# A change to a kernel

A Trainium2 kernel in raw Bass. Each change is traced through the code before it is run; then its result is given, and at the end why.

## The inputs

From the reference program:

~~~python
D_MODEL = 1024
BATCH = 1
SEQ = 256
DEPTH = 2
N_MIXERS = 2
N_A_LAYERS = (DEPTH + N_MIXERS - 1) // N_MIXERS
N_B_LAYERS = DEPTH // N_MIXERS
ATTN_HEAD_DIM = 128
ATTN_HEADS = D_MODEL // ATTN_HEAD_DIM
MOBA_BLOCK = 256
MOBA_TOPK = 3
Q_CHUNK = 128
ROPE_THETA = 10000.0
SSM_EXPAND = 2
SSM_D_INNER = SSM_EXPAND * D_MODEL
SSM_HEAD_DIM = 64
SSM_HEADS = SSM_D_INNER // SSM_HEAD_DIM
SSM_GROUPS = 8
SSM_HEADS_PER_GROUP = SSM_HEADS // SSM_GROUPS
SSM_STATE = 128
SSM_CONV = 4
SSM_CHUNK = 128
SSM_CONV_DIM = SSM_D_INNER + 2 * SSM_GROUPS * SSM_STATE
SSM_IN_DIM = SSM_D_INNER + SSM_CONV_DIM + SSM_HEADS
D_FF = 2816
EPS = 1e-6
DEPTH_2 = 1
HG_HEADS = 8
HG_DK = 128
HG_DV = D_MODEL // HG_HEADS
HG_CHUNK = 64
RET_HEADS = 8
RET_DV = D_MODEL // RET_HEADS
RET_DK = RET_DV // 2
RET_CHUNK = 128
ROPE_BASE = 10000.0
HG_Q = HG_HEADS * HG_DK
HG_V = HG_HEADS * HG_DV
RET_Q = RET_HEADS * RET_DK
RET_V = RET_HEADS * RET_DV
D_IN = sum(SPLITS)
_drawn_inputs = setup_inputs
def setup_inputs(seed=0):
    out = dict(first_inputs(seed))
    for name, value in second_inputs(seed + 1).items():
        if name != "x":
            out[name + "_2"] = value
    return out
def setup_inputs(seed=0):
    import zlib
    import numpy as np
    out = dict(_drawn_inputs(seed))
    spreads = {}
    factors = {'attn_q_norm': 4.641,
     'attn_k_norm': 5.414,
     'ssm_conv_b': 3.041,
     'norm_g_2': 6.492,
     'b_ada_2': 6.115,
     'hg_lb_logits_2': 8.0,
     'hg_norm_g_2': 8.0,
     'ret_norm_g_2': 8.0}
    for name, (base, spread) in spreads.items():
        noise = np.random.default_rng([zlib.crc32(name.encode()), seed]).standard_normal(out[name].shape)
        drawn = base * np.exp(spread * noise) if base else spread * noise
        out[name] = __import__('jax').numpy.asarray(drawn.astype(out[name].dtype))
    for name, factor in factors.items():
        out[name] = (out[name] * factor).astype(out[name].dtype)
    return out
~~~

## The kernel

This version passes the check below. Parts that the changes do not touch are left out, as marked.

~~~python
from contextlib import ExitStack
import numpy as np
import concourse.bass as bass
from concourse import mybir
F32 = mybir.dt.float32
R32 = mybir.dt.float32r
I32 = mybir.dt.int32
U32 = mybir.dt.uint32
ALU = mybir.AluOpType
ACT = mybir.ActivationFunctionType
X_AXIS = mybir.AxisListType.X
P = 128
SEQ = 256
TT = SEQ // P
D = 1024
KD = D // P
# ... lines 17 to 20 left out
HEADS = 8
HD = 128
SCALE = HD ** -0.5
HALF = HD // 2
# ... lines 25 to 35 left out
HG_C = 64
LEVELS = 6
RH = 8
RDK = 64
# ... lines 40 to 45 stand in the diff
TWO_PI_MID = float(np.round((2 * np.pi - TWO_PI_HI) * 2 ** 20) / 2 ** 20)
TWO_PI_LO = float(2 * np.pi - TWO_PI_HI - TWO_PI_MID)
ROUND = 1.5 * 2.0 ** 23
def first_constants():
    i = np.arange(P)
    ident = np.eye(P)
# ... lines 52 to 97 left out
FIRST_UNIT, UNITS = {}, 0
# ... lines 99 to 101 left out
def place(unit, step=0, per=0):
    return unit + per * step, unit % SLOTS, unit // SLOTS + per // SLOTS * step
def build(nc, w, out):
    with ExitStack() as ctx:
        sems = {}
        def sem(name):
            if name not in sems:
                sems[name] = ctx.enter_context(nc.semaphore(name))
            return sems[name]
# ... lines 111 to 134 left out
        hT_hi = keep("hT_hi", [P, KD, SEQ], R32)
# ... lines 136 to 151 left out
        rstd = keep("rstd", [P, TT])
        neg_half = keep("neg_half", [P, 2 * SH])
        gate2 = keep("gate2", [P, D])
        mod_cols = keep("mod_cols", [P, 16])
        gain2 = keep("gain2", [P, KD])
        silu_c = keep("silu_c", [P, KD])
        table_use = keep("table_use", [P, 1])
        WORK = top[0]
        psum = ctx.enter_context(nc.psum_tensor("psum", [P, 8, 512], F32))
# ... lines 161 to 163 left out
        ident, ones = c1("ident"), c1("ones")
# ... lines 165 to 176 left out
        xn = norm("xn", [P, TT, D])
        SEEN = (slice(0, P), slice(P, 3 * P))
        r, r_end = region(WORK)
        oT_hi = (r("oT_hi", [P, 4, SEQ], R32), hT_hi[:, 4:8, :])
        oT_lo = (r("oT_lo", [P, 4, SEQ], R32), hT_lo[:, 4:8, :])
# ... lines 182 to 218 left out
        xT = r("xT", [P, 2, 4, SEQ])
# ... lines 220 to 245 left out
        h_tmp = zoned("pair", "h_tmp", [P, KD, SEQ])
        hg_exp = zoned("exp", "hg_exp", [P, HEADS, SEQ])
        hg_pair = zoned("pair", "hg_pair", [P, HEADS, SEQ])
        hg_q = zoned("query", "hg_q", [P, HEADS, SEQ])
        hg_k = zoned("key", "hg_k", [P, HEADS, SEQ])
        hg_b = zoned("sum", "hg_b", [P, HEADS, SEQ])
# ... lines 252 to 275 left out
        gain_row = r("gain_row", [P, D])
# ... lines 277 to 281 left out
        hg_last = r("hg_last", [P, HEADS, SEQ // HG_C])
# ... lines 283 to 291 left out
        def load_unit(sp, unit, halves, step=0, per=0):
# ... lines 293 to 297 left out
        def split_hi(act, unit, step=0, per=0):
# ... lines 299 to 304 left out
            act.activation(w_hi[:, slot, :], raw[:, slot, :], ACT.Copy).then_inc(sem("hi_ready"), 1)
        def split_lo(dve, unit, step=0, per=0):
            if unit >= UNITS:
                return
            n, slot, _ = place(unit, step, per)
            dve.wait_ge(sem("hi_ready"), n + 1)
            dve.tensor_tensor(w_lo[:, slot, :], raw[:, slot, :], w_hi[:, slot, :].bitcast(F32), ALU.subtract)\
               .then_inc(sem("lo_ready"), 1)
# ... lines 313 to 322 left out
        def use_unit(pe, unit, step=0, per=0):
# ... lines 324 to 327 left out
        def pair_banks(c):
            b = 2 * (c % 2)
            return (b, b + 1)
        def linear_unit(pe, unit, k0, tiles, a_hi, a_lo, banks, ready=None):
            hi, lo = use_unit(pe, unit)
# ... lines 333 to 343 left out
        def linear_chunk(pe, unit, k0s, a_hi, a_lo, banks, ready=None):
            for j, k0 in enumerate(k0s):
                linear_unit(pe, unit + j, k0, k0s[-1] + 4, a_hi, a_lo, banks, ready)
        def turned_chunk(pe, unit, banks, ready=None, between=None):
            for j in range(2):
                hi, lo = use_unit(pe, unit + j)
# ... lines 350 to 364 left out
        def turned_x(n, k):
            return psum[:, turned_x_bank(n, k), (k % 2) * SEQ:(k % 2 + 1) * SEQ]
        def squares(act, n):
            for h in range(2):
                for t in range(TT):
                    if n:
                        act.wait_ge(sem("x_added"), 4 * (n - 1) + 2 * h + t + 1)
                    else:
                        act.wait_ge(sem("x_in"), 16 * TT)
# ... lines 374 to 384 stand in the diff
                squares(act, n)
            split_hi(act, late_unit)
        def hT_hi_tiles(act, n, gain, ks):
            for k in ks:
                act.wait_ge(sem("xT"), KD * n + (k | 1) + 1)
                act.activation(hT_hi[:, k, :], turned_x(n, k), ACT.Copy, scale=col(gain[0], gain[1] + k))\
                   .then_inc(sem("hT_hi"), 1)
        def hT_lo_tiles(dve, n, gain, ks):
            for k in ks:
                dve.wait_ge(sem("hT_hi"), KD * n + (k | 1) + 1)
                dve.scalar_tensor_tensor(hT_lo[:, k, :], turned_x(n, k), col(gain[0], gain[1] + k),
                                         hT_hi[:, k, :].bitcast(F32), ALU.mult, ALU.subtract).then_inc(sem("hT"), 1)
        def norm_pool(pool, n):
# ... lines 398 to 400 left out
            order(pool.tensor_scalar(meansq[:, :], meansq[:, :], 1.0 / D, EPS, ALU.mult, ALU.add))
            pool.tensor_tensor(rstd[:, :], meansq[:, :], neg_half[:, 0:TT], ALU.pow).then_inc(sem("rstd"), 1)
# ... lines 403 to 417 stand in the diff
        def second_and_third(stage):
            return FIRST_UNIT[stage] + 1, FIRST_UNIT[stage] + 2
        def norm_pe(pe, n, deferred, xn_before=0):
            for k in range(KD):
# ... lines 422 to 428 stand in the diff
                            pe.wait_ge(sem("x_in"), 16 * TT)
                    m = pe.transpose(psum[:, turned_x_bank(n, k), (k % 2) * SEQ + t * P:(k % 2) * SEQ + (t + 1) * P],
                                     (x if deferred else xn)[:, t, k * P:(k + 1) * P], ident)
                m.then_inc(sem("xT"), 1)
# ... lines 433 to 466 left out
        def ffn_pe(pe, f, n, before_last=None):
            u0 = FIRST_UNIT[f]
            def gate_up(u, c, step=0, per=0, first=False, banks=GU_BANKS):
                for h in range(2):
                    if u + h:
                        hi, lo = use_unit(pe, u + h, step, per)
                    else:
                        hi, lo = (part[:, 0, :].rearrange("p (k n) -> p k n", k=4) for part in (w_hi, w_lo))
                    if h == 0 and not first and banks == GU_BANKS:
                        pe.wait_ge(sem("ffn_hid"), TT * (NFC * FFNS.index(f) + c))
                    for kk in range(4):
# ... lines 478 to 482 left out
                        if first:
                            pe.wait_ge(sem("hT"), KD * n + k + 1)
# ... lines 485 to 493 left out
            def down(u, c, step=0, per=0, first=False, last=False, ks=(0, 1)):
# ... lines 495 to 497 left out
                hi = w_hi[:, slot, :].rearrange("p (k n) -> p k n", k=2)
                lo = w_lo[:, slot, :].rearrange("p (k n) -> p k n", k=2)
# ... lines 500 to 546 left out
        def ffn_act(act, f, n):
            u0 = FIRST_UNIT[f]
            def gate(u, c, step=0, per=0, first=False, banks=GU_BANKS):
                act.wait_ge(sem("unit_used"), place(u, step, per)[0] + 1)
                if first:
                    act.wait_ge(sem("rstd"), n + 1)
# ... lines 553 to 581 left out
        def ffn_dve(dve, f, before_last=None):
# ... lines 583 to 590 left out
            def turned(c, hi=hidT_hi, lo=hidT_lo):
                dve.wait_ge(sem("ffn_hidT_hi"), NFC * FFNS.index(f) + c + 1)
                dve.tensor_tensor(lo[:, :, :], psum[:, 2, :].rearrange("p (k n) -> p k n", k=2),
                                  hi[:, :, :].bitcast(F32), ALU.subtract).then_inc(sem("ffn_hidT"), 1)
# ... lines 595 to 638 left out
        def late_loads_pool(pool):
# ... lines 640 to 646 left out
            pool.dma_start(gains[:, 0, :], w["attn_q_norm"][0].partition_broadcast(P)).then_inc(sem("pos_in"), 16)
            pool.dma_start(gains[:, 1, :], w["attn_k_norm"][0].partition_broadcast(P)).then_inc(sem("pos_in"), 16)
# ... lines 649 to 688 left out
        def keep_busy(pe, count):
            for _ in range(count):
                pe.matmul(psum[:, 0, :], hidT_lo[:, 0, 0:P], hidT_lo[:, :, :], start=True, stop=True)
        def start_pe(pe):
# ... lines 693 to 697 left out
            pe.transpose(psum[:, 5, 0:n], rows_in[0:n, :], ident[0:n, 0:n]).then_inc(sem("rows_turned"), 1)
            norm_pe(pe, 0, True)
            keep_busy(pe, BUSY_AFTER_X)
        def other_vectors_pe(pe):
# ... lines 702 to 704 left out
            pe.transpose(psum[:, 3, P:2 * P], taps_in[:, :], ident).then_inc(sem("rows_turned"), 1)
# ... lines 706 to 710 left out
        def start_act(act):
# ... lines 712 to 715 left out
            def first_hi(k):
                cs = slice(k * UNIT // 4, (k + 1) * UNIT // 4)
                act.activation(w_hi[:, 0, cs], raw[:, 0, cs], ACT.Copy).then_inc(sem("first_hi" if k < 3 else "hi_ready"), 1)
# ... lines 719 to 759 left out
        def rope_tables_dve(dve):
            dve.wait_ge(sem("trig"), 1)
            sin, cos = trig[:, 0, :, :], trig[:, 1, :, :]
            for g, name in enumerate(("q", "k")):
                for part, half, table, sign, h in (("cos", 0, cos, 1.0, 0), ("cos", 1, cos, 1.0, 1),
                                                   ("sin", 0, sin, -1.0, 1), ("sin", 1, sin, 1.0, 0)):
                    gain = gains[:, g:g + 1, h * HALF:(h + 1) * HALF].broadcast_to([P, TT, HALF])
# ... lines 767 to 782 left out
        def mod_dve(dve):
            dve.wait_ge(sem("mod_ready"), 2)
            dve.tensor_copy(mod_cols[:, :], psum[:, 3, 0:2 * KD]).then_inc(sem("mod_read"), 1)
            dve.wait_ge(sem("mod_read"), 2)
            dve.scalar_tensor_tensor(gain2[:, :], mod_cols[:, KD:2 * KD], 1.0, col("norm_g_2", 0, KD),
                                     ALU.add, ALU.mult).then_inc(sem("gain2"), 1)
# ... lines 789 to 793 left out
        FIRST_SLOT = 7
        HEAD_SLOTS = HEADS + 3
# ... lines 796 to 810 left out
        def attn_pe(pe):
            norm_pe(pe, 1, True)
            u = FIRST_UNIT["qkv"]
            for c in range(6):
                if c >= 2:
                    pe.wait_ge(sem("qkv_copied"), TT * (c - 1))
                for j in range(2):
                    linear_unit(pe, u + 2 * c + j, 4 * j, KD, hT_hi, hT_lo, pair_banks(c),
                                ("hT", KD * 1) if c == 0 else None)
# ... lines 820 to 847 stand in the diff
                pe.wait_ge(sem("qkT"), h + 1)
                if h:
# ... lines 850 to 854 left out
            if h is not None:
                pe.wait_ge(sem("probT"), h + 1)
                pe.wait_ge(sem("qkv_copied"), TT * (5 + h // 4))
                if h:
                    pe.wait_ge(sem("oT"), h)
# ... lines 860 to 881 left out
        def attn_act(act):
            u = FIRST_UNIT["qkv"]
            norm_act(act, 1, ("mix_norm", 0), True, u - 1 + SLOTS)
            act.wait_ge(sem("rstd"), 2)
            for i in range(12):
# ... lines 887 to 889 left out
                if i % 2:
                    act.wait_ge(sem("unit_used"), u + i + 1)
                    n0 = QKV_COLUMNS[c]
                    to = qk[:, :, n0:n0 + 512] if n0 < 2 * D else v_sb[:, :, n0 - 2 * D:n0 - 2 * D + 512]
                    for t in range(TT):
                        act.activation(to[:, t, :], psum[:, pair_banks(c)[t], :], ACT.Copy, scale=rstd[:, t:t + 1])\
# ... lines 896 to 899 left out
                        act.wait_ge(sem("qkv_copied"), TT * (c + 1))
                        act.activation(qk_sq[:, :, :], to, ACT.Square).then_inc(sem("qk_sq"), 1)
# ... lines 902 to 912 stand in the diff
        def head_slot_act(act, slot):
            h = head_in(slot, 3)
            if h is not None:
                act.wait_ge(sem("o_ready"), h + 1)
                act.activation(oT_hi[h // 4][:, h % 4, :], psum[:, 7, 0:SEQ], ACT.Copy).then_inc(sem("oT_hi"), 1)
            h = head_in(slot, 0)
            if h is not None:
# ... lines 920 to 922 left out
                act.activation(qkT[:, h % 2, :, :], psum[:, 4, :].rearrange("p (j n) -> p j n", j=2), ACT.Copy)\
                   .then_inc(sem("qkT"), 1)
            h = head_in(slot, 2)
            if h is not None:
# ... lines 927 to 929 left out
                act.activation(probT[:, h % 2, :], psum[:, 6, 0:3 * P], ACT.Copy).then_inc(sem("probT"), 1)
            h = head_in(slot, 1)
            if h is not None:
                act.wait_ge(sem("bias"), h + 1)
                if h >= 2:
                    act.wait_ge(sem("prob_turned"), h - 1)
                for t in range(TT):
                    act.activation(prob[:, h % 2, SEEN[t]], psum[:, 5, SEEN[t]], ACT.Exp,
                                   bias=bias_s[:, h, t:t + 1], scale=q_scale(h)[:, t:t + 1],
# ... lines 939 to 950 left out
        def roped_chunk(c):
            n0 = QKV_COLUMNS[c]
            both = heads(qk[:, :, n0:n0 + 512])
            return "q" if n0 < D else "k", both, both[:, :, :, 0:HALF], both[:, :, :, HALF:HD]
        def by_head(table):
            return table.unsqueeze(2).broadcast_to([P, TT, 4, table.shape[2]])
        def attn_dve(dve):
            u = FIRST_UNIT["qkv"]
            norm_dve(dve, 1, ("mix_norm", 0), True, second_and_third("qkv"))
            for i in range(12):
                c = i // 2
                bias_dve(dve, i - FIRST_SLOT)
                if i % 2 and c < ROPED:
                    qk_norm_dve(dve, c)
# ... lines 965 to 983 stand in the diff
            cs = slice(4 * c, 4 * c + 4)
# ... lines 985 to 988 left out
            part = SCALE ** -2 if n0 < D else 1.0
# ... lines 990 to 1007 left out
        def bias_dve(dve, slot):
            order = in_order(dve, "vector_order")
            h = head_in(slot, 1)
            if h is not None:
# ... lines 1012 to 1017 left out
                dve.scalar_tensor_tensor(bias_s[:, h, :], top_s[:, h, :], -1.0, q_scale(h), ALU.mult, ALU.mult)\
                   .then_inc(sem("bias"), 1)
        def prob_dve(dve, slot):
            order = in_order(dve, "vector_order")
            h = head_in(slot, 3)
            if h is not None:
                dve.wait_ge(sem("oT_hi"), h + 1)
                to, hi = (o[h // 4][:, h % 4, :] for o in (oT_lo, oT_hi))
                dve.tensor_tensor(to, psum[:, 7, 0:SEQ], hi.bitcast(F32), ALU.subtract).then_inc(sem("oT"), 1)
            h = head_in(slot, 1)
            if h is not None:
                dve.wait_ge(sem("exps"), 2 * h + 2)
                order(dve.reciprocal(inv_s[:, h, :], sum_s[:, h, :]))
                for t in range(TT):
                    dve.tensor_scalar(prob[:, h % 2, SEEN[t]], prob[:, h % 2, SEEN[t]], inv_s[:, h, t:t + 1], None,
                                      ALU.mult).then_inc(sem("prob"), 1)
# ... lines 1034 to 1059 left out
        def ssm_sp(sp):
# ... lines 1061 to 1064 left out
            load_unit(sp, u, [(dst[:, k:k + 4, :], src[:, k:k + 4, :]) for k in (0, 4)])
            load_linear(sp, "ssm_xbc_last", "ssm_w_in", DI + 512 * DT_CHUNK, (0, 4), CHUNKS - DT_CHUNK)
# ... lines 1067 to 1072 stand in the diff
                slot = FIRST_UNIT["ssm_dt"] % SLOTS
                to = psum[:, 6, 0:SEQ]
                for k in range(KD):
                    a, b = (part[:, slot, k * SH:k * SH + P] for part in (w_hi, w_lo))
                    pe.matmul(to, a, hT_hi[:, k, :], start=k == 0, stop=False)
                    pe.matmul(to, a, hT_lo[:, k, :], start=False, stop=False)
                    m = pe.matmul(to, b, hT_hi[:, k, :], start=False, stop=k == KD - 1)
# ... lines 1080 to 1106 left out
            def z_unit(j):
# ... lines 1108 to 1112 left out
                hi, lo = use_unit(pe, FIRST_UNIT["ssm_z"] + j)
# ... lines 1114 to 1199 left out
        def ssm_act(act):
            norm_act(act, 4, ("mix_norm", KD), False, FIRST_UNIT["ssm_xbc"] - 1 + SLOTS)
            def copy_rows(c):
                act.wait_ge(sem("rows_ready"), c + 1)
                if c < X_CHUNKS:
                    act.activation(xs[:, :, 512 * c:512 * (c + 1)], psum[:, 4:6, :], ACT.Copy).then_inc(sem("rows"), 1)
# ... lines 1206 to 1209 left out
            for c in range(CHUNKS):
                if c == DT_CHUNK:
                    act.wait_ge(sem("unit_used"), FIRST_UNIT["ssm_dt"] + 1)
                    act.wait_ge(sem("rows"), X_CHUNKS)
                    act.activation(head_rows[0:SH, :], psum[0:SH, 6, 0:SEQ], ACT.Copy).then_inc(sem("head_rows"), 1)
# ... lines 1215 to 1232 left out
                if c == SUMS_CHUNK:
                    act.wait_ge(sem("a_sums"), 1)
                    act.activation(head_rows[0:SH, :], psum[0:SH, 6, 0:SEQ], ACT.Copy).then_inc(sem("head_rows"), 1)
# ... lines 1236 to 1249 left out
            act.activation(per_head["end_decay"][:, :], per_head["end_decay"][:, :], ACT.Exp).then_inc(sem("decays"), 1)
            act.activation(per_head["start_decay"][:, :], per_token["a_sum"][:, 1, :], ACT.Exp)\
               .then_inc(sem("decays"), 1)
            def exps(i):
                act.wait_ge(sem("ssm_diff"), HPG * (i + 1))
                act.activation(cum(i), cum(i), ACT.Exp).then_inc(sem("decay"), 1)
            def copy_states(g):
                act.wait_ge(sem("state_sums"), g + 1)
                act.activation(states[:, g % 2, :], psum[:, 6, GW:2 * GW], ACT.Copy).then_inc(sem("states"), 1)
# ... lines 1259 to 1281 left out
            for j in range(ITEMS // 2 + 1):
# ... lines 1283 to 1285 left out
                if j < ITEMS // 2 and j % 2:
                    act.wait_ge(sem("unit_used"), FIRST_UNIT["ssm_z"] + j + 1)
                    act.activation(z[:, :, 512 * q:512 * (q + 1)], psum[:, 0:TT, :], ACT.Copy).then_inc(sem("z"), 1)
# ... lines 1289 to 1314 left out
        def ssm_pool(pool):
            for name, src in (("dt_bias", "ssm_dt_bias"), ("a_rate", "ssm_a_log"), ("d_skip", "ssm_d")):
                pool.dma_start(per_head[name][:, :], w[src][0].partition_broadcast(P)).then_inc(sem("per_head_in"), 16)
# ... lines 1318 to 1484 left out
        NT = len(TURNED)
# ... lines 1486 to 1488 left out
        def second_sp(sp):
# ... lines 1490 to 1496 left out
            for t in range(TT):
                sp.wait_ge(sem(f"final_{t}"), 2)
                sp.dma_start(out[0, t * P:(t + 1) * P, :], xn[:, t, :]).then_inc(sem("stored"), 16)
            sp.wait_ge(sem("stored"), 16 * TT)
        def second_pe(pe):
# ... lines 1502 to 1509 left out
            for i in range(TICKS):
# ... lines 1511 to 1513 left out
                hi, lo = use_unit(pe, u + 2 * NT + i)
# ... lines 1515 to 1535 left out
        def second_pe_tick(pe, i):
            s = i - 1
            if 0 <= s < STEPS:
# ... lines 1539 to 1541 left out
                else:
                    pe.wait_ge(sem("hg_k"), half + 1)
                if s >= 2:
                    pe.wait_ge(sem("hg_att"), s - 1)
                for hh in range(4):
                    h = 4 * half + hh
                    for t in range(TT):
                        ts = slice(t * P, (t + 1) * P)
                        a, b = (hg_pair, hg_pair) if level else (hg_k, hg_q)
                        at_ = (hh % 2) * SEQ + t * P
                        m = pe.matmul(psum[:, 4 + 2 * half + hh // 2, at_:at_ + P], a[:, h, ts], b[:, h, ts],
# ... lines 1553 to 1559 stand in the diff
                    m = pe.transpose(psum[:, 4 + n // 4, n % 4 * P:(n % 4 + 1) * P],
                                     hg_k[:, h, t * P:(t + 1) * P], ident)
                    if n % 8 == 7:
                        m.then_inc(sem("hg_k_turned"), 1)
            if i in (STATES_12, STATE_3):
                for c in ((0, 1) if i == STATES_12 else (2,)):
                    t, rows = c // 2, slice(c % 2 * HG_C, (c % 2 + 1) * HG_C)
# ... lines 1567 to 1569 left out
                    for h in range(HEADS):
                        m = pe.matmul(psum[:, 4 + 2 * (c % 2) + h // 4, h % 4 * P:(h % 4 + 1) * P],
                                      hg_k_rows[rows, h * TT + t, :], hg_v[rows, t, h * P:(h + 1) * P],
# ... lines 1573 to 1579 stand in the diff
                        bank = psum[:, 4 + 2 * t + h // 4, h % 4 * P:(h % 4 + 1) * P]
                        pe.matmul(bank, hg_att[:, h * TT + t, :], hg_v[:, t, h * P:(h + 1) * P], start=True, stop=False,
                                  skip_group_check=True)
                        for c in ((1,) if t == 0 else (2, 3)):
                            rows = slice(c % 2 * HG_C, (c % 2 + 1) * HG_C)
                            m = pe.matmul(bank[rows, :], hg_q[:, h, c * HG_C:(c + 1) * HG_C], hg_s[c - 1][:, h, :],
# ... lines 1586 to 1626 left out
        def second_loads(act):
            act.dma_start(const2[:, :], w["second_constants"]).then_inc(sem("const2_in"), 16)
            act.dma_start(gain_row[:, :], w["hg_norm_g_2"][0].partition_broadcast(P)).then_inc(sem("gain_a_in"), 16)
        def blocks_of(ap, size):
# ... lines 1631 to 1639 stand in the diff
            def leave(c):
                act.wait_ge(sem("unit_used"), u + 2 * c + 2)
                n0, b = CHUNKS2[c], pair_banks(c)[0]
                src = psum[:, b:b + 2, :]
                cs = slice(n0 % D, n0 % D + 512)
                if c < NT:
                    hs = slice(4 * (c % 2), 4 * (c % 2) + 4)
                    to = hg_q if c < 2 else hg_k
                    act.activation(to[:, hs, :], src.rearrange("p b (h n) -> p (b h) n", h=2),
                                   ACT.Silu if c < 2 else ACT.Sigmoid).then_inc(sem("in2_out"), 1)
                elif n0 < HG_Z:
                    act.activation(hg_v[:, :, cs], src, ACT.Copy).then_inc(sem("in2_out"), 1)
                elif n0 < RQ:
                    act.activation(gate_a[:, :, cs], src, ACT.Silu).then_inc(sem("in2_out"), 1)
                elif n0 < RV:
                    act.activation(ret_qk[:, :, (n0 - RQ) // 512, :], src, ACT.Copy).then_inc(sem("in2_out"), 1)
                elif n0 < RZ:
                    act.activation(ret_v[:, :, cs], src, ACT.Copy).then_inc(sem("in2_out"), 1)
# ... lines 1658 to 1669 left out
            for half in range(2):
                act.wait_ge(sem("hg_f"), 4 * half + 4)
                act.wait_ge(sem("hg_k"), half + 1)
                hs = slice(4 * half, 4 * half + 4)
                act.activation(hg_b[:, hs, :], hg_b[:, hs, :], ACT.Ln).then_inc(sem("hg_log"), 1)
# ... lines 1675 to 1691 left out
            for t in range(TT):
                act.wait_ge(sem("rstd"), 8 + t)
                act.activation(xn[:, t, 0:512], scaled[:, t, 0:512], ACT.Copy, scale=rstd[:, t:t + 1])\
                   .then_inc(sem(f"final_{t}"), 1)
        def second_act_tick(act, i):
            s = i - 1
            if 2 <= s < STEPS:
                hs = slice(4 * (s % 2), 4 * (s % 2) + 4)
                act.wait_ge(sem("hg_diff"), 2 * (s - 1))
# ... lines 1701 to 1709 stand in the diff
            if i == K_ROWS + 1:
                for b in range(2):
                    act.wait_ge(sem("hg_k_turned"), b + 1)
                    act.activation(hg_k_rows[:, 8 * b:8 * b + 8, :],
                                   psum[:, 4 + 2 * b:6 + 2 * b, :].rearrange("p b (n c) -> p (b n) c", c=P), ACT.Copy)\
                       .then_inc(sem("hg_k_rows"), 1)
            if i == STATES_12 + 1:
                act.wait_ge(sem("hg_updates"), 1)
                act.activation(hg_s[0][:, :, :], psum[:, 4:6, :].rearrange("p b (h e) -> p (b h) e", e=P), ACT.Copy)\
                   .then_inc(sem("hg_s1"), 1)
            if i == OUT_A + 1:
                for t in range(TT):
                    act.wait_ge(sem("out_a_ready"), t + 1)
                    act.activation(out_a[:, t, :].rearrange("p (b n) -> p b n", b=2), psum[:, 4 + 2 * t:6 + 2 * t, :],
                                   ACT.Copy).then_inc(sem("out_a"), 1)
# ... lines 1725 to 1732 left out
            if i == RET_STATE + 1:
                act.wait_ge(sem("ret_state_ready"), 1)
                act.activation(ret_state[:, :, :], psum[:, 4, :].rearrange("p (j e) -> p j e", e=P), ACT.Copy)\
                   .then_inc(sem("ret_state"), 1)
            if i == OUT_B + 1:
                act.wait_ge(sem("head_ss"), TT)
                for t in range(TT):
                    act.wait_ge(sem("out_b_ready"), t + 1)
                    act.activation(out_b[:, t, :].rearrange("p (j a e) -> p a j e", a=2, e=P),
                                   psum[:, 4 + 2 * t:6 + 2 * t, :].rearrange("p a (j e) -> p a j e", e=P), ACT.Copy)\
                       .then_inc(sem("out_b"), 1)
                for t in range(TT):
                    act.wait_ge(sem("out_b"), TT)
# ... lines 1746 to 1751 stand in the diff
                size, hs = 2 ** level, slice(4 * half, 4 * half + 4)
                mid = size // 2
                b, e = blocks_of(hg_b[:, hs, :], size), blocks_of(hg_exp[:, hs, :], size)
                ref = b[:, :, mid - 1:mid].broadcast_to([P, 4 * SEQ // size, mid])
                pool.wait_ge(sem("hg_b"), 4 * half + 4)
                if s >= 4:
# ... lines 1758 to 1764 stand in the diff
            pool.wait_ge(sem("hg_att"), STEPS)
            pool.wait_ge(sem("in2_out"), NT + 4)
# ... lines 1767 to 1781 left out
            for h in range(2):
                cs = slice(512 * h, 512 * (h + 1))
                pool.wait_ge(sem("gated"), h + 1)
                pool.tensor_tensor(gate_a[:, :, cs], gate_a[:, :, cs], across_tokens(gain_row[:, cs]), ALU.mult)\
# ... lines 1786 to 1790 left out
            pool.wait_ge(sem("ret_T"), 4)
            pool.tensor_tensor(ret_q_cross[:, :, :], ret_T[:, :, 0, P:SEQ], c2("xi").rearrange("p (j t) -> p j t", t=P),
# ... lines 1793 to 1800 stand in the diff
                pool.tensor_tensor(gate_b[:, :, cs], gate_b[:, :, cs], across_tokens(gain_row[:, cs]), ALU.mult)\
# ... lines 1802 to 1808 stand in the diff
                pool.wait_ge(sem("sumsq"), 4 * 7 + 2 + t + 1)
                order(pool.tensor_tensor(meansq[:, ts], sumsq[:, 0, ts], sumsq[:, 1, ts], ALU.add))
                order(pool.tensor_scalar(meansq[:, ts], meansq[:, ts], 1.0 / D, EPS, ALU.mult, ALU.add))
                pool.tensor_tensor(rstd[:, ts], meansq[:, ts], neg_half[:, ts], ALU.pow).then_inc(sem("rstd"), 1)
        def across_tokens(row):
            return row.unsqueeze(1).broadcast_to([P, TT, row.shape[1]])
        def head_rstd_pool(pool, a):
# ... lines 1816 to 1818 left out
            pool.tensor_tensor(head_rstd[:, a, :], head_ms[:, a, :], neg_half[:, 0:TT * HEADS], ALU.pow)\
                .then_inc(sem("head_rstd"), 1)
        def second_dve(dve):
            l0, l1 = col("hg_lb_logits_2", 0, HEADS), col("hg_lb_logits_2", HEADS, HEADS)
            order = in_order(dve, "vector_order")
            order(dve.tensor_tensor(lb_top[:, :], l0, l1, ALU.max))
# ... lines 1825 to 1841 stand in the diff
            order(dve.tensor_tensor(lb_top[:, :], lb_e[:, 0, :], lb_e[:, 1, :], ALU.add))
            order(dve.reciprocal(lb_rest[:, :], lb_top[:, :]))
            order(dve.tensor_tensor(lb[:, :], lb_e[:, 0, :], lb_rest[:, :], ALU.mult))
            order(dve.tensor_scalar(lb_rest[:, :], lb[:, :], -1.0, 1.0, ALU.mult, ALU.add))
            u = FIRST_UNIT["in2"]
            for c in range(NT):
                split_lo(dve, u + 2 * c + SLOTS)
                split_lo(dve, u + 2 * c + 1 + SLOTS)
                if c >= 2:
# ... lines 1851 to 1857 left out
                    dve.tensor_scalar(hg_k[:, hs, :], hg_b[:, hs, :], -1.0, 1.0, ALU.mult, ALU.add)\
                       .then_inc(sem("hg_k"), 1)
            dve.wait_ge(sem("const2_in"), 16)
            dve.wait_ge(sem("att_clear"), 1)
            for half in range(2):
                dve.wait_ge(sem("hg_log"), half + 1)
                for h in range(4 * half, 4 * half + 4):
                    dve.tensor_tensor_scan(hg_b[:, h, :], c2("keep"), hg_b[:, h, :], 0.0, ALU.mult, ALU.add)\
                       .then_inc(sem("hg_b"), 1)
# ... lines 1867 to 1879 left out
            split_lo(dve, FIRST_UNIT["out2"] + SLOTS)
            for h in range(2):
                cs = slice(512 * h, 512 * (h + 1))
                dve.wait_ge(sem("unit_used"), FIRST_UNIT["out2"] + h + 3)
                for t in range(TT):
# ... lines 1885 to 1891 stand in the diff
                           .then_inc(sem("gained_x"), 1)
            for t in range(TT):
                dve.wait_ge(sem("rstd"), 8 + t)
                dve.scalar_tensor_tensor(xn[:, t, cs], x[:, t, cs], rstd[:, t:t + 1], gain_row[:, cs],
                                         ALU.mult, ALU.mult).then_inc(sem(f"final_{t}"), 1)
        def second_dve_lo(dve, k):
            dve.wait_ge(sem("hT_hi"), 6 * KD + k + 1)
            dve.tensor_tensor(hT_lo[:, k, :], h_tmp[:, k, :], hT_hi[:, k, :].bitcast(F32), ALU.subtract)\
               .then_inc(sem("hT"), 1)
        def gate(dve, c):
            n = 2 * (CHUNKS2[c] >= GB) + CHUNKS2[c] % D // 512
# ... lines 1903 to 1938 left out
        def second_dve_tick(dve, i):
            s = i - 1
            if 2 <= s < STEPS:
# ... lines 1942 to 1945 left out
                dve.wait_ge(sem("hg_exp"), s - 1)
# ... lines 1947 to 1952 left out
            if 0 <= s < STEPS:
# ... lines 1954 to 1958 left out
                dve.copy_predicated(hg_att[:, 8 * half:8 * half + 8, :], mask,
# ... lines 1960 to 1975 stand in the diff
                        dve.scalar_tensor_tensor(hg_s[c][:, h, :], hg_s[c - 1][:, h, :], hg_last[:, h, c:c + 1],
# ... lines 1977 to 1980 left out
            if i == RET_SCORES + 1:
# ... lines 1982 to 1984 left out
                for b in range(4):
                    js = slice(2 * (b % 2), 2 * (b % 2) + 2)
# ... lines 1987 to 2021 left out
        def _(act):
# ... lines 2023 to 2027 left out
            ffn_act(act, "ffn2_0", 2)
# ... lines 2029 to 2031 left out
            norm_act(act, 5, ("ffn2_norm", KD), True, FIRST_UNIT["ffn2_1"] - 1 + SLOTS)
# ... lines 2033 to 2036 left out
        def _(dve):
# ... lines 2038 to 2044 stand in the diff
            ssm_dve(dve)
            norm_dve(dve, 5, ("ffn2_norm", KD), True, second_and_third("ffn2_1")[1:])
# ... lines 2047 to 2080 left out
~~~

## The check

Each version is built for the chip and then run in the instruction-level simulator with its race detector on. The run must end, and the outputs must be finite and agree with the reference within bounds. A version can fail by a data race, a semaphore race, a deadlock, NaN or inf, wrong values, a read of memory that it has not written, or a refusal by the build. The simulator fills memory that was never written with NaN and refuses most reads of bytes that still belong to an earlier tile.

## Change 1, to the kernel above

~~~diff
--- before.py
+++ after.py
@@ -40,6 +40,7 @@
 RHALF = RDK // 2
 SLOTS = 3
 BUSY_BEFORE_X, BUSY_AFTER_X = 10, 4
+BUSY_BEFORE_XN = 14
 UNIT = 4 * 512
 PARTS = 2
 TWO_PI_HI = 6.28125
@@ -374,11 +375,13 @@
                     cs = slice(512 * h, 512 * (h + 1))
                     act.activation(xn[:, t, cs], x[:, t, cs], ACT.Square, accum_out=sumsq[:, h, t:t + 1])\
                        .then_inc(sem("sumsq"), 1)
+        HALVES = (slice(0, D // 2), slice(D // 2, D))
         def norm_act(act, n, gain, deferred, late_unit=UNITS):
             if not deferred:
                 squares(act, n)
                 act.wait_ge(sem("rstd"), n + 1)
-                act.activation(xn[:, 1, :], x[:, 1, :], ACT.Copy, scale=rstd[:, 1:2]).then_inc(sem("xn"), 1)
+                for cs in HALVES:
+                    act.activation(xn[:, 1, cs], x[:, 1, cs], ACT.Copy, scale=rstd[:, 1:2]).then_inc(sem("xn_1"), 1)
             if gain:
                 hT_hi_tiles(act, n, gain, range(KD))
             if deferred:
@@ -403,15 +406,13 @@
         def norm_dve(dve, n, gain, deferred, units=()):
             early, late = units[:-1], units[-1:]
             if not deferred:
+                dve.wait_ge(sem("rstd"), n + 1)
+                for cs in HALVES:
+                    dve.tensor_scalar(xn[:, 0, cs], x[:, 0, cs], rstd[:, 0:1], None, ALU.mult).then_inc(sem("xn_0"), 1)
+            if gain:
+                hT_lo_tiles(dve, n, gain, range(4))
                 for unit in early:
                     split_lo(dve, unit)
-                dve.wait_ge(sem("rstd"), n + 1)
-                dve.tensor_scalar(xn[:, 0, :], x[:, 0, :], rstd[:, 0:1], None, ALU.mult).then_inc(sem("xn"), 1)
-            if gain:
-                hT_lo_tiles(dve, n, gain, range(4))
-                if deferred:
-                    for unit in early:
-                        split_lo(dve, unit)
                 hT_lo_tiles(dve, n, gain, range(4, KD))
             for unit in late:
                 split_lo(dve, unit)
@@ -422,7 +423,7 @@
                 for t in range(TT):
                     if k % 4 == 0:
                         if not deferred:
-                            pe.wait_ge(sem("xn"), xn_before + TT)
+                            pe.wait_ge(sem(f"xn_{t}"), xn_before + k // 4 + 1)
                         elif n:
                             pe.wait_ge(sem("x_added"), 4 * (n - 1) + 2 * (k // 4) + t + 1)
                         else:
@@ -820,28 +821,24 @@
                     head_slot_pe(pe, 2 * c + j - FIRST_SLOT)
             pe.wait_ge(sem("qkv_copied"), TT * 6)
             u = FIRST_UNIT["wo"]
-            def wo_tiles(j, ks):
+            def wo_tile(j, k):
                 n = BY_ROWS[j][1]
                 hi, lo = use_unit(pe, u + j)
-                for k in ks:
-                    pe.wait_ge(sem("oT"), k + 1)
-                    for t in range(TT):
-                        to = psum[:, pair_banks(n)[t], :]
-                        a, b = (o[:, k % 4, t * P:(t + 1) * P] for o in (oT_hi[k // 4], oT_lo[k // 4]))
-                        pe.matmul(to, a, hi[:, k % 4, :], start=k == 0, stop=False)
-                        pe.matmul(to, a, lo[:, k % 4, :], start=False, stop=False)
-                        m = pe.matmul(to, b, hi[:, k % 4, :], start=False, stop=k == HEADS - 1)
-                if ks[-1] % 4 == 3:
+                pe.wait_ge(sem("oT"), k + 1)
+                for t in range(TT):
+                    to = psum[:, pair_banks(n)[t], :]
+                    a, b = (o[:, k % 4, t * P:(t + 1) * P] for o in (oT_hi[k // 4], oT_lo[k // 4]))
+                    pe.matmul(to, a, hi[:, k % 4, :], start=k == 0, stop=False)
+                    pe.matmul(to, a, lo[:, k % 4, :], start=False, stop=False)
+                    m = pe.matmul(to, b, hi[:, k % 4, :], start=False, stop=k == HEADS - 1)
+                if k % 4 == 3:
                     m.then_inc(sem("unit_used"), 1)
-            for slot in range(12 - FIRST_SLOT, HEAD_SLOTS):
-                k = slot - (12 - FIRST_SLOT)
-                wo_tiles(2 * (k // 4), (k,))
-                wo_tiles(2 * (k // 4) + 1, (k,))
+            fill = {5: ((0, 0), (0, 1)), 6: ((1, 0), (0, 2)), 7: ((1, 1), (0, 3)), 8: ((1, 2), (1, 3)),
+                    9: ((2, 4), (2, 5)), 10: ((2, 6), (3, 4)), 11: ((3, 5), (2, 7), (3, 6), (3, 7))}
+            for slot in range(12 - FIRST_SLOT, HEAD_SLOTS + 1):
+                for j, k in fill[slot]:
+                    wo_tile(j, k)
                 head_slot_pe(pe, slot)
-            for j in (2, 3):
-                wo_tiles(j, (6,))
-            for j in (2, 3):
-                wo_tiles(j, (7,))
         def head_slot_pe(pe, slot):
             h = head_in(slot, 1)
             if h is not None:
@@ -902,11 +899,13 @@
                 split_hi(act, u + i + SLOTS)
                 if i == 0:
                     trig_act(act)
+                if i == FIRST_SLOT - 1:
+                    act.activation(table_use[:, :], ident[:, 0:1], ACT.Exp)
                 head_slot_act(act, i - FIRST_SLOT)
             u = FIRST_UNIT["wo"]
             for slot in range(12 - FIRST_SLOT, HEAD_SLOTS):
                 head_slot_act(act, slot)
-                if slot == 8:
+                if slot == 7:
                     split_hi(act, u + SLOTS)
             split_hi(act, u + 1 + SLOTS)
             split_hi(act, u + 2 + SLOTS)
@@ -965,19 +964,17 @@
                 split_lo(dve, u + i + SLOTS)
                 if i == 0:
                     rope_tables_dve(dve)
+                prob_dve(dve, i - FIRST_SLOT)
                 if i % 2 == 0 and 1 <= c <= ROPED:
                     rope_dve(dve, c - 1)
-                prob_dve(dve, i - FIRST_SLOT)
             u = FIRST_UNIT["wo"]
             for slot in range(12 - FIRST_SLOT, HEAD_SLOTS):
                 bias_dve(dve, slot)
                 prob_dve(dve, slot)
-                if slot == 8:
+                if slot == 7:
                     split_lo(dve, u + SLOTS)
             split_lo(dve, u + 1 + SLOTS)
             for h in range(2):
-                if h:
-                    split_lo(dve, u + 2 + SLOTS)
                 dve.wait_ge(sem("unit_used"), u + 3 + h)
                 add_half(dve, h, pair_banks(h))
         def qk_norm_dve(dve, c):
@@ -1067,6 +1064,7 @@
             load_linear(sp, "ssm_z", "ssm_w_in", 0, (0, 4), DI // 512)
             load_linear(sp, "ssm_out", "ssm_w_out", 0, (0, 4, 8, 12), 2)
         def ssm_pe(pe):
+            keep_busy(pe, BUSY_BEFORE_XN)
             norm_pe(pe, 4, False)
             def step_sizes():
                 use_unit(pe, FIRST_UNIT["ssm_dt"])
@@ -1553,7 +1551,7 @@
                                       start=True, stop=True)
                 m.then_inc(sem("hg_products"), 1)
             if i == K_ROWS:
-                pe.wait_ge(sem("hg_ke"), 1)
+                pe.wait_ge(sem("hg_decayed"), 2)
                 pe.wait_ge(sem("hg_att"), STEPS)
                 for n in range(HEADS * TT):
                     h, t = divmod(n, TT)
@@ -1573,7 +1571,7 @@
                                       start=True, stop=True)
                     m.then_inc(sem("hg_updates"), 1)
             if i == OUT_A:
-                pe.wait_ge(sem("hg_qe"), 1)
+                pe.wait_ge(sem("hg_decayed"), 1)
                 pe.wait_ge(sem("hg_s"), 2 * HEADS)
                 for t in range(TT):
                     for h in range(HEADS):
@@ -1631,9 +1629,15 @@
             return ap.rearrange("p h (n b) -> p (h n) b", b=size)
         def second_act(act):
             norm_act(act, 6, None, False, FIRST_UNIT["in2"] - 1 + SLOTS)
-            for k in range(KD):
-                act.wait_ge(sem("h_tmp"), k + 1)
+            act.wait_ge(sem("gain2"), 1)
+            for k in range(0, KD, 2):
+                act.wait_ge(sem("xT"), 6 * KD + k + 2)
+                act.activation(h_tmp[:, k + 1, :], turned_x(6, k + 1), ACT.Identity, bias=mod_cols[:, k + 1:k + 2],
+                               scale=gain2[:, k + 1:k + 2]).then_inc(sem("h_odd"), 1)
+                act.wait_ge(sem("h_even"), k // 2 + 1)
                 act.activation(hT_hi[:, k, :], h_tmp[:, k, :], ACT.Copy).then_inc(sem("hT_hi"), 1)
+                act.wait_ge(sem("h_odd"), k // 2 + 1)
+                act.activation(hT_hi[:, k + 1, :], h_tmp[:, k + 1, :], ACT.Copy).then_inc(sem("hT_hi"), 1)
             act.wait_ge(sem("lb_diff"), 2)
             act.activation(lb_e[:, :, :], lb_e[:, :, :], ACT.Exp).then_inc(sem("lb_e"), 1)
             u = FIRST_UNIT["in2"]
@@ -1701,9 +1705,9 @@
                 act.activation(hg_exp[:, hs, :], hg_exp[:, hs, :], ACT.Exp).then_inc(sem("hg_exp"), 1)
             if i == STEPS + 1:
                 act.wait_ge(sem("hg_pair"), 2 * (STEPS - 2))
-                act.activation(hg_exp[:, :, :], hg_b[:, :, :], ACT.Exp).then_inc(sem("hg_exp_b"), 1)
+                act.activation(hg_exp[:, :, :], hg_b[:, :, :], ACT.Exp).then_inc(sem("hg_ends"), 1)
                 act.activation(hg_last[:, :, :], blocks_of(hg_b[:, :, :], HG_C)[:, :, HG_C - 1].rearrange(
-                    "p (h c) -> p h c", h=HEADS), ACT.Exp).then_inc(sem("hg_last"), 1)
+                    "p (h c) -> p h c", h=HEADS), ACT.Exp).then_inc(sem("hg_ends"), 1)
             if i == STEPS + 2:
                 act.wait_ge(sem("hg_end_diff"), 1)
                 act.activation(hg_exp[:, :, :], hg_exp[:, :, :], ACT.Exp).then_inc(sem("hg_exp_end"), 1)
@@ -1746,6 +1750,7 @@
                     act.activation(square_b[:, t, :], out_b[:, t, :], ACT.Square).then_inc(sem("square_b"), 1)
         def second_pool(pool):
             norm_pool(pool, 6)
+            pool.wait_ge(sem("hT"), 7 * KD)
             pool.memset(hg_att[:, :, :], 0.0).then_inc(sem("att_clear"), 1)
             for s in range(2, STEPS):
                 level, half = divmod(s, 2)
@@ -1758,7 +1763,7 @@
                     pool.wait_ge(sem("hg_pair"), 2 * (s - 3))
                 pool.tensor_tensor(e[:, :, 0:mid], ref, b[:, :, 0:mid], ALU.subtract).then_inc(sem("hg_diff"), 1)
                 pool.tensor_tensor(e[:, :, mid:size], b[:, :, mid:size], ref, ALU.subtract).then_inc(sem("hg_diff"), 1)
-            pool.wait_ge(sem("hg_qe"), 1)
+            pool.wait_ge(sem("hg_decayed"), 1)
             b, e = blocks_of(hg_b[:, :, :], HG_C), blocks_of(hg_exp[:, :, :], HG_C)
             pool.tensor_tensor(e, b[:, :, HG_C - 1:HG_C].broadcast_to([P, HEADS * SEQ // HG_C, HG_C]), b, ALU.subtract)\
                 .then_inc(sem("hg_end_diff"), 1)
@@ -1793,8 +1798,8 @@
                                ALU.mult).then_inc(sem("ret_q_cross"), 1)
             head_rstd_pool(pool, 0)
             pool.wait_ge(sem("gained"), 2)
-            pool.dma_start(gain_row[:, :], w["ret_norm_g_2"][0].partition_broadcast(P)).then_inc(sem("gain_b_in"), 16)
-            pool.wait_ge(sem("gain_b_in"), 16)
+            pool.dma_start(gain_row[:, :], w["ret_norm_g_2"][0].partition_broadcast(P)).then_inc(sem("gain_in"), 16)
+            pool.wait_ge(sem("gain_in"), 16)
             pool.wait_ge(sem("in2_out"), NT + 12)
             for h in range(2):
                 cs = slice(512 * h, 512 * (h + 1))
@@ -1802,7 +1807,7 @@
                     .then_inc(sem("gained"), 1)
             head_rstd_pool(pool, 1)
             pool.wait_ge(sem("gained"), 4)
-            pool.dma_start(gain_row[:, :], w["final_g_2"][0].partition_broadcast(P)).then_inc(sem("final_gain_in"), 16)
+            pool.dma_start(gain_row[:, :], w["final_g_2"][0].partition_broadcast(P)).then_inc(sem("gain_in"), 16)
             order = in_order(pool, "gpsimd_order")
             for t in range(TT):
                 ts = slice(t, t + 1)
@@ -1825,17 +1830,19 @@
             for n, l in enumerate((l0, l1)):
                 dve.tensor_tensor(lb_e[:, n, :], l, lb_top[:, :], ALU.subtract).then_inc(sem("lb_diff"), 1)
             early, late = second_and_third("in2")
-            split_lo(dve, early)
             norm_dve(dve, 6, None, False)
             mod_dve(dve)
-            for k in range(KD):
-                dve.wait_ge(sem("xT"), 6 * KD + (k | 1) + 1)
-                if k == 0:
-                    dve.wait_ge(sem("gain2"), 1)
-                dve.tensor_scalar(h_tmp[:, k, :], turned_x(6, k),
-                                  gain2[:, k:k + 1], mod_cols[:, k:k + 1], ALU.mult, ALU.add).then_inc(sem("h_tmp"), 1)
+            dve.wait_ge(sem("gain2"), 1)
+            for k in range(0, KD, 2):
+                dve.wait_ge(sem("xT"), 6 * KD + k + 2)
+                dve.tensor_scalar(h_tmp[:, k, :], turned_x(6, k), gain2[:, k:k + 1], mod_cols[:, k:k + 1],
+                                  ALU.mult, ALU.add).then_inc(sem("h_even"), 1)
                 if k:
+                    second_dve_lo(dve, k - 2)
                     second_dve_lo(dve, k - 1)
+                if k == 4:
+                    split_lo(dve, early)
+            second_dve_lo(dve, KD - 2)
             second_dve_lo(dve, KD - 1)
             split_lo(dve, late)
             dve.wait_ge(sem("lb_e"), 1)
@@ -1885,7 +1892,7 @@
                     order(dve.tensor_tensor(scaled[:, t, cs], psum[:, 2 * h + t, :], gate2[:, cs], ALU.mult))
                     dve.tensor_tensor(x[:, t, cs], scaled[:, t, cs], x[:, t, cs], ALU.add).then_inc(sem("x_added"), 1)
                 if h == 0:
-                    dve.wait_ge(sem("final_gain_in"), 16)
+                    dve.wait_ge(sem("gain_in"), 32)
                     dve.wait_ge(sem("x_added"), 4 * 6 + 2)
                     for t in range(TT):
                         dve.tensor_tensor(scaled[:, t, cs], x[:, t, cs], gain_row[:, cs], ALU.mult)\
@@ -1960,16 +1967,16 @@
                                     psum[:, 4 + 2 * half:6 + 2 * half, :].rearrange("p b (n t) -> p (b n) t", t=P))\
                    .then_inc(sem("hg_att"), 1)
             if i == STEPS + 1:
-                dve.wait_ge(sem("hg_exp_b"), 1)
-                dve.tensor_tensor(hg_q[:, :, :], hg_q[:, :, :], hg_exp[:, :, :], ALU.mult).then_inc(sem("hg_qe"), 1)
+                dve.wait_ge(sem("hg_ends"), 1)
+                dve.tensor_tensor(hg_q[:, :, :], hg_q[:, :, :], hg_exp[:, :, :], ALU.mult).then_inc(sem("hg_decayed"), 1)
             if i == STEPS + 2:
                 dve.wait_ge(sem("hg_exp_end"), 1)
-                dve.tensor_tensor(hg_k[:, :, :], hg_k[:, :, :], hg_exp[:, :, :], ALU.mult).then_inc(sem("hg_ke"), 1)
+                dve.tensor_tensor(hg_k[:, :, :], hg_k[:, :, :], hg_exp[:, :, :], ALU.mult).then_inc(sem("hg_decayed"), 1)
             for c, tick in ((1, STATES_12 + 1), (2, STATE_3 + 1)):
                 if i == tick:
                     dve.wait_ge(sem("hg_updates"), c + 1)
                     dve.wait_ge(sem("hg_s1"), 1)
-                    dve.wait_ge(sem("hg_last"), 1)
+                    dve.wait_ge(sem("hg_ends"), 2)
                     if c == 2:
                         dve.wait_ge(sem("hg_s"), HEADS)
                     for h in range(HEADS):
@@ -2038,7 +2045,7 @@
             start_dve(dve)
             ffn_dve(dve, "ffn1_0", before_last=other_vectors_dve)
             attn_dve(dve)
-            norm_dve(dve, 2, ("ffn2_norm", 0), True, second_and_third("ffn2_0")[1:])
+            norm_dve(dve, 2, ("ffn2_norm", 0), True, second_and_third("ffn2_0"))
             ffn_dve(dve, "ffn2_0")
             norm_dve(dve, 3, ("ffn1_norm", KD), True, second_and_third("ffn1_1"))
             ffn_dve(dve, "ffn1_1")
~~~

### Trace

1. The diff, hunk by hunk.
 - `BUSY_BEFORE_XN = 14` is a new constant.
 - `norm_act`/`norm_dve`: `xn` is written in column halves and `xn` becomes `xn_0`/`xn_1`. Early `split_lo` moves behind four `hT_lo` tiles.
 - `norm_pe`: new wait on `xn_{t}`.
 - `attn_pe`: the wo tiles are reordered by `fill`, with one more slot.
 - `attn_act`: a dummy Exp into `table_use`; `split_hi` at slot 7.
 - `attn_dve`: `prob_dve` before `rope_dve`; `split_lo` at slot 7; the split of wo+5 is removed.
 - `ssm_pe`: `keep_busy` writes bank 0.
 - `hg_qe`/`hg_ke` become `hg_decayed`; `hg_exp_b`/`hg_last` become `hg_ends`; the two gain DMAs share `gain_in`.
 - `second_act`/`second_dve`: the `h_tmp` production is divided, odd tiles on ScalarE and even tiles on VectorE.
 - `second_pool`: a wait on `hT` before the memset.
 - Norm 2 gets both units of `second_and_third("ffn2_0")`.

2. The `xn_0`/`xn_1` counts. Each undeferred norm adds two to each name (two halves). In norm 4, `xn_before + k // 4 + 1` is 1 at k=0 and 2 at k=4, and columns 0..511 cover k=0..3. For norm 6 the old count before it was 2 (one per token tile), and a base of 2 equally suits two halves per name. The call with that base is left out. Each name has one producing engine, so no foreign increment can meet a wait. The squares that use `xn` as scratch finish before `rstd`, which both writers await.

3. The early split in norm 4. Could VectorE now block PE? `hT_lo_tiles` needs `hT_hi`, which needs `xT`, which needs only the `xn` halves already issued. No link needs the delayed weight unit. It closes.

4. The `fill` order. For n=0 the k order is (0,0),(0,1),(0,2),(0,3),(2,4),(2,5),(2,6),(2,7); for n=1 it is (1,0)..(1,3),(3,4)..(3,7). All 16 tiles appear once, each chain starts at k=0 and stops at k=7, and the two chains use banks 0,1 and 2,3. `unit_used` rises for units 0, 1, 2, 3 in order. The latest `oT` needs: slot 5 needs 2 (VectorE slot 4), slot 9 needs 6 (slot 8), slot 10 needs 7 (slot 9), slot 11 needs 8 (slot 10). None needs a PE slot not yet issued. `add_half(0)` awaits u+3, which (2,7) supplies, while PE proceeds on banks 2,3.

5. Splits at slot 7. Unit wo+3 reuses the slot of wo+0, released by (0,3) before `head_slot_pe(7)`. Its first use is (3,4) at slot 10. The dropped split is wo+5, which is `ffn2_0`+1 with four wo units; `second_and_third("ffn2_0")` supplies exactly that, then +2, so `lo_ready` still counts in order.

6. `prob_dve` before `rope_dve`. They coincide only at i=8, slot 1, with `rope_dve(3)` behind. Does head 0 need chunk 3? `bias_dve(1)` for the same head already preceded that rope in the passing order, and the extra wait, `exps` 2, follows `bias` on ScalarE. Thus no cycle arises there.

7. The dummy Exp reads `ident`, loaded long before and known through `xT`. It writes `table_use`, whose other uses are not shown in the diff.

8. `keep_busy` in `ssm_pe` reads `hidT_lo`, whose last writes PE awaited for the last FFN down products. It overwrites bank 0. Whether a reader of FFN results still uses bank 0 depends on left-out bank choices; no verdict rests on it.

9. Merged semaphores. `hg_decayed`: the second increment depends on `hg_exp_end`, then `hg_end_diff`, which awaits `hg_decayed` 1, so the value 1 always means the query product. `hg_ends`: two ScalarE instructions in a strict FIFO queue, 1 then 2. `gain_in`: the second DMA is issued after the wait for 16 and after `gained` 4, so 32 means both. The pool wait on `hT` 56 is met by norms 0..5 (48) plus eight; VectorE awaits `att_clear` only after those eight.

10. The `h_tmp` division: data first. ScalarE awaits `gain2`, which VectorE raises after `mod_cols` is written, so bias and scale are ready. The even copy awaits `h_even`, the odd copy `h_odd`. `second_dve_lo(1)` at k=2 awaits `hT_hi` 50, behind the odd write. All eight `hT` increments occur. The SBUF side has an order.

11. The PSUM side of the same hunk. `turned_x(n, k)` is `psum[:, turned_x_bank(n, k), (k % 2) * SEQ:(k % 2 + 1) * SEQ]`: even and odd tiles take the two 256-column halves of a 512-column bank. The body of `turned_x_bank` is left out, but the halves and the `(k | 1) + 1` waits point to k and k+1 sharing a bank. In trip k=0 VectorE runs `dve.wait_ge(sem("xT"), 6 * KD + k + 2)` and reads `turned_x(6, 0)`; ScalarE awaits the same value 50 and reads `turned_x(6, 1)`. Both have also awaited `gain2` 1. Is either ordered after the other? ScalarE's `h_even` wait stands after its PSUM read; VectorE's `second_dve_lo` comes after its read as well. In trip k=4, the value is 54 for both, and again neither read awaits the other's.

12. Does this count when both only read? The Trainium skill's PSUM page says that ScalarE-read with VectorE-read on one bank and quadrant collides, even at disjoint columns, and returns wrong data. The passing code respects that: `hT_lo_tiles` waits for `hT_hi` at `(k | 1) + 1`, until ScalarE has finished both halves, though data need only k+1. The old norm 6 had VectorE alone read these tiles. The new pair lacks that protection.

13. Weighing. Counts, units, accumulation chains and merged semaphores hold. The fault found is two unordered reads by two engines of one bank in each of four trips of norm 6. The forecast is a bank conflict; the remaining doubt is whether the detector counts two reads and the unseen `turned_x_bank`.

Verdict before the run: it fails with a data race (chance of passing: 27 in 100).

### Result

The version failed with a data race.

~~~text
PsumBankConflict: PSUM bank conflict (core 0): Activation READ(psum) and the earlier DVE READ(psum) both use PSUM bank 2, partitions 0-31, and nothing orders them: the earlier instruction is DVE instruction #751 and engine Activation is only synchronized with DVE instructions through #750.
Prior Instruction I-3688 : DVE TensorScalarPtr wait:S[xT]>=50 out=[dt.float32@h_tmp_140_set:[[2048, 128], [1, 256]]] in=[dt.float32@psum_set+1024:[[4096, 128], [1, 256]], dt.float32@gain2_70_set:[[8, 128], [1, 1]], dt.float32@mod_cols_69_set:[[16, 128], [1, 1]]] op0=AluOpType.mult reverse0=False op1=AluOpType.add reverse1=False apply_transpose=False is_tensor_scalar_addr=False is_scalar_tensor_tensor=False is_tensor_tensor_scan=False negate_second_output=False  update:S[h_even]++1
Current Instruction I-2199 : ACT Activation wait:S[xT]>=50 out=[dt.float32@h_tmp_140_set+256:[[2048, 128], [1, 256]]] in=[dt.float32@psum_set+1280:[[4096, 128], [1, 256]], dt.float32@mod_cols_69_set+1:[[16, 128], [1, 1]], dt.float32@gain2_70_set+1:[[8, 128], [1, 1]], 0] func=ActivationFunctionType.Identity  update:S[h_odd]++1
~~~

## Trying a fix

Step 11 found it: DVE #751 is the read of `turned_x(6, 0)`, the Activation is that of `turned_x(6, 1)`, both in bank 2 behind `xT` 50. ScalarE knows VectorE only through #750. Its PSUM read needs the `h_even` wait in front, in all four trips.

~~~diff
--- before.py
+++ after.py
@@ -1633,7 +1633,7 @@
             for k in range(0, KD, 2):
                 act.wait_ge(sem("xT"), 6 * KD + k + 2)
+                act.wait_ge(sem("h_even"), k // 2 + 1)
                 act.activation(h_tmp[:, k + 1, :], turned_x(6, k + 1), ACT.Identity, bias=mod_cols[:, k + 1:k + 2],
                                scale=gain2[:, k + 1:k + 2]).then_inc(sem("h_odd"), 1)
-                act.wait_ge(sem("h_even"), k // 2 + 1)
                 act.activation(hT_hi[:, k, :], h_tmp[:, k, :], ACT.Copy).then_inc(sem("hT_hi"), 1)
                 act.wait_ge(sem("h_odd"), k // 2 + 1)
~~~

The moved wait puts each odd read after the even read of its pair; counts stay 1 to 4. VectorE raises `h_even` before it waits for that trip's `hT_hi`, so no cycle arises. VectorE may read the next pair while ScalarE reads the odd tile, which is safe if the left-out `turned_x_bank` gives that pair another bank, as is likely. Later changes in the second block could still hide a fault; a pass is more likely than not. Chance of passing: 77 in 100.

The patched version passed the check.

The pass confirms that the moved `h_even` wait cures the fault, in the simulator, as the patched version was not run on a chip. It gives up the overlap of the two reads of a pair; the division between engines stays. The forecast guessed at the left-out `turned_x_bank`, so that neighbouring pairs lie in different banks cannot be read from the printed lines. Its "that trip's `hT_hi`" is off: in trip k VectorE waits only for the previous trip's copies, which still leaves no cycle.

## Why change 1 failed

The deciding rule is on the Trainium skill's PSUM page: two engines may not access one bank and quadrant at the same time, reads against reads and disjoint columns included. In the passing kernel VectorE alone read these tiles in norm 6, and ScalarE copied from `h_tmp`.

By the skill page a chip would be harmed whenever the reads overlap: a `PSUM_COLLISION` error and mostly wrong data (not run on a chip).

The trace in hindsight. The forecast of a data race was right; steps 11 and 12 decided it. Step 11 inferred the shared bank from slices and waits because `turned_x_bank` is left out, and the message confirms it for the first pair. The message also settles step 13's doubt whether two reads count. Step 4's banks lean on `BY_ROWS` and step 6's trip on `ROPED`, both unprinted. Step 8's doubt about `keep_busy` on bank 0 stayed open; the patched version leaves that call in place and passes, which clears it in the simulator only.

To carry over. When PSUM tiles once read by one engine are divided between ScalarE and VectorE, map each tile to its bank and quadrant; keep the two engines in different banks or different quadrants, or order the reads, since disjoint columns and read-only use do not help.
